# A change to a kernel

A Trainium2 kernel in Tile. Each change is traced through the code before it is run; then its result is given, and at the end why.

## The inputs

From the reference program:

~~~python
D_MODEL = 1024
BATCH = 1
SEQ = 2048
DEPTH = 2
DEC_BATCH = 8
DEC_SEQ = 8
PAST_LEN = 4096
PAGE_SIZE = 128
N_A = DEPTH // 2
N_B = DEPTH - N_A
D_RNN = D_MODEL
N_RNN_BLOCKS = 8
RNN_BLOCK = D_RNN // N_RNN_BLOCKS
CONV_W = 4
RGLRU_C = 8.0
N_HEADS = 16
HEAD_DIM = D_MODEL // N_HEADS
D_ATTN = N_HEADS * HEAD_DIM
Q_BLOCK = 128
EPS = 1e-6
kernel_name = "hawk_fox_yoco_step"
_drawn_inputs = setup_inputs
def setup_inputs(seed: int = 0) -> dict:
    key = jax.random.key(seed)
    ks = list(jax.random.split(key, 32))
    f32 = jnp.float32
    n_pages = PAST_LEN // PAGE_SIZE
    n_used = DEC_BATCH * n_pages
    n_pool = n_used + n_used // 4
    nrm = lambda k, s, sc: jax.random.normal(k, s, f32) * sc
    x_prompt = nrm(ks[0], (BATCH, SEQ, D_MODEL), 1.0)
    x_sample = nrm(ks[1], (DEC_BATCH, DEC_SEQ, D_MODEL), 1.0)
    b_f = jax.random.uniform(ks[2], (N_HEADS,), f32, 1.0, 6.0)
    cache_k = nrm(ks[3], (n_pool, PAGE_SIZE, N_HEADS, HEAD_DIM), 1.0)
    cache_v = nrm(ks[4], (n_pool, PAGE_SIZE, N_HEADS, HEAD_DIM), 1.0)
    cache_logf = jax.nn.log_sigmoid(nrm(ks[5], (n_pool, PAGE_SIZE, N_HEADS), 1.0) + b_f)
    state_rnn = nrm(ks[6], (N_A, DEC_BATCH, D_RNN), 0.5)
    state_conv = nrm(ks[7], (N_A, DEC_BATCH, CONV_W - 1, D_RNN), 1.0)
    page_table = jax.random.permutation(ks[8], n_pool)[:n_used].reshape(DEC_BATCH, n_pages).astype(jnp.int32)
    p_lam = jax.random.uniform(ks[9], (N_A, D_RNN), f32, 0.9, 0.999)
    return {
        "x_prompt": x_prompt,
        "x_sample": x_sample,
        "cache_k": cache_k,
        "cache_v": cache_v,
        "cache_logf": cache_logf,
        "state_rnn": state_rnn,
        "state_conv": state_conv,
        "page_table": page_table,
        "a_pre_norm": 1.0 + nrm(ks[10], (N_A, D_MODEL), 0.05),
        "a_post_norm": 1.0 + nrm(ks[11], (N_A, D_MODEL), 0.05),
        "a_w_in": nrm(ks[12], (N_A, D_MODEL, 2 * D_RNN), D_MODEL ** -0.5),
        "a_conv_w": nrm(ks[13], (N_A, CONV_W, D_RNN), CONV_W ** -0.5),
        "a_conv_b": nrm(ks[14], (N_A, D_RNN), 0.02),
        "a_w_ga": nrm(ks[15], (N_A, N_RNN_BLOCKS, RNN_BLOCK, RNN_BLOCK), RNN_BLOCK ** -0.5),
        "a_b_ga": nrm(ks[16], (N_A, D_RNN), 0.1),
        "a_w_gx": nrm(ks[17], (N_A, N_RNN_BLOCKS, RNN_BLOCK, RNN_BLOCK), RNN_BLOCK ** -0.5),
        "a_b_gx": nrm(ks[18], (N_A, D_RNN), 0.1),
        "a_lambda": jnp.log(p_lam) - jnp.log1p(-p_lam),
        "a_w_out": nrm(ks[19], (N_A, D_RNN, D_MODEL), D_RNN ** -0.5),
        "kv_norm": 1.0 + nrm(ks[20], (D_MODEL,), 0.05),
        "w_kv": nrm(ks[21], (D_MODEL, 2 * D_ATTN + N_HEADS), D_MODEL ** -0.5),
        "b_f": b_f,
        "b_pre_norm": 1.0 + nrm(ks[22], (N_B, D_MODEL), 0.05),
        "b_post_norm": 1.0 + nrm(ks[23], (N_B, D_MODEL), 0.05),
        "b_w_in": nrm(ks[24], (N_B, D_MODEL, 2 * D_ATTN), D_MODEL ** -0.5),
        "b_w_out": nrm(ks[25], (N_B, D_ATTN, D_MODEL), D_ATTN ** -0.5),
    }
def setup_inputs(seed=0):
    import zlib
    import numpy as np
    out = dict(_drawn_inputs(seed))
    spreads = {}
    factors = {}
    for name, (base, spread) in spreads.items():
        noise = np.random.default_rng([zlib.crc32(name.encode()), seed]).standard_normal(out[name].shape)
        drawn = base * np.exp(spread * noise) if base else spread * noise
        out[name] = __import__('jax').numpy.asarray(drawn.astype(out[name].dtype))
    for name, factor in factors.items():
        out[name] = (out[name] * factor).astype(out[name].dtype)
    return out
~~~

## The kernel

This version passes the check below. Parts that the changes do not touch are left out, as marked.

~~~python
from contextlib import ExitStack
from itertools import islice
import concourse.bass as bass
import concourse.tile as tile
from concourse import mybir
from concourse.bass import ds
from concourse.masks import make_identity
from concourse._compat import with_exitstack
F32 = mybir.dt.float32
F32R = mybir.dt.float32r
I32 = mybir.dt.int32
AF = mybir.ActivationFunctionType
ALU = mybir.AluOpType
AX = mybir.AxisListType
PSUM = bass.MemoryType.PSUM
DRAM = bass.MemoryType.DRAM
P = 128
D = 1024
KB = 8
SEQ = 2048
DB = 8
DS = 8
NSAMP = DB * DS
H = 16
HD = 64
NPG = 32
NPOOL = 320
NEG = -1.0e30
# ... lines 29 to 40 left out
FIRST = 2
# ... lines 42 to 45 left out
NQ = 5
class Turns:
    def __init__(self, nc, pattern):
        table = {"V": nc.vector, "G": nc.gpsimd, "A": nc.scalar}
        self.engines = [table[c] for c in pattern]
        self.i = 0
    def __call__(self):
        e = self.engines[self.i % len(self.engines)]
        self.i += 1
        return e
def f(ap):
    return ap.bitcast(F32)
@with_exitstack
def tile_hawk_fox(
    ctx: ExitStack,
    tc: tile.TileContext,
    x_prompt, x_sample, cache_k, cache_v, cache_logf, state_rnn, state_conv, page_table,
# ... lines 63 to 65 left out
):
    nc = tc.nc
    V, A, G, T, S = nc.vector, nc.scalar, nc.gpsimd, nc.tensor, nc.sync
    def cp(eng, out, in_):
        if eng is A:
            A.copy(out, in_)
        elif eng is G:
            G.tensor_scalar(out, in_, 1.0, 0.0, op0=ALU.mult, op1=ALU.add)
        else:
            V.tensor_copy(out, in_)
    def tt(eng, out, a, b, op):
        eng.tensor_tensor(out, a, b, op=op)
# ... lines 78 to 87 left out
    class SC:
        def __init__(self, i, t0, n, width):
            self.i, self.t0 = i, t0
            self.samp = NSAMP if i == 0 else 0
            self.cols = self.samp + n
            self.g0 = 0 if i == 0 else NSAMP + t0
# ... lines 94 to 97 left out
            self.mh = max(w for _, w in self.groups)
            self.tiles = [(0, NSAMP, True, 0)] if i == 0 else []
            self.tiles += [(self.samp + j, P, False, t0 + j) for j in range(0, n, P)]
    def super_chunks(sizes, width):
        assert sum(sizes) == SEQ
        return [SC(i, sum(sizes[:i]), n, width) for i, n in enumerate(sizes)]
    sca, scb = super_chunks(CHUNKS_A, 384), super_chunks(CHUNKS_B, 512)
    dram = ctx.enter_context(tc.tile_pool(name="dram", bufs=1, space=DRAM))
    def dt_(name, shape):
        return dram.tile(shape, F32, name=name, tag=name)
    for s in sca:
        s.oh, s.ol = ({c0: dt_(f"o{x}{s.i}_{c0}", [D, C]) for c0, C in s.groups} for x in "hl")
    xh_d, xl_d = dt_("xhd", [D, CHUNKS_B[2]]), dt_("xld", [D, CHUNKS_B[2]])
    og_d = [dt_(f"ogd{qc}", [D, 512]) for qc in range(SEQ // 512)]
    x1s_d = dt_("x1s", [NSAMP, D])
    x1_d = dt_("x1", [SEQ, D])
    kth_d, ktl_d = dt_("kth", [D, SEQ]), dt_("ktl", [D, SEQ])
    qth_d, qtl_d = dt_("qth", [D, SEQ]), dt_("qtl", [D, SEQ])
    sg_d = dt_("sgd", [D, SEQ])
# ... lines 117 to 123 stand in the diff
    def ct(name, shape, dtype=F32):
        return const.tile(shape, dtype, name=name, tag=name)
    ident = ct("ident", [P, P])
    make_identity(nc, ident)
    ones = ct("ones", [P, P])
    G.memset(ones[:, :], 1.0)
    gv = ct("gv", [P, KB, 43])
    hb_ga, hb_gx = ct("hb_ga", [P, KB]), ct("hb_gx", [P, KB])
    nsp4, psp4 = ct("nsp4", [P, KB]), ct("psp4", [P, KB])
    bfB = ct("bfB", [P, H])
    wfh, wfl = ct("wfh", [P, KB, H], F32R), ct("wfl", [P, KB, H], F32R)
    halo = ct("halo", [P, KB, 3])
    G.memset(halo[:, :, :], 0.0)
    hcar = ct("hcar", [P, KB])
# ... lines 138 to 140 left out
    st_s = ct("st_s", [P, KB, 32])
    st_p = ct("st_p", [P, KB, 4])
    sgs = ct("sgs", [P, KB, NSAMP])
    oTs = ct("oTs", [P, KB, NSAMP])
    pt1 = ct("pt1", [1, DB * NPG], I32)
    S.dma_start(pt1[:, :], page_table.rearrange("b p -> (b p)").rearrange("(o n) -> o n", o=1))
    def sbuf(es, name, side=None):
        return es.enter_context(tc.tile_pool(name=name, bufs=1, side=side, reuse_waits="tile"))
    def banks(es, name, n):
        return es.enter_context(tc.tile_pool(name=name, bufs=n, space=PSUM, reuse_waits="tile"))
# ... lines 151 to 156 left out
    def rsqrt(ss, m, scale, post=None, w=1):
        mt, y, t = (small.tile([P, 4], F32, name=f"nr_{c}", tag=f"nr_{c}")[:m, :w] for c in "myt")
        V.tensor_scalar(mt, ss, scale, EPS, op0=ALU.mult, op1=ALU.add)
        V.tensor_scalar(y.bitcast(I32), mt.bitcast(I32), -0.5, RSQRT_MAGIC, op0=ALU.mult, op1=ALU.add)
        for it in range(3):
# ... lines 162 to 167 left out
            if it == 2 and post is not None:
# ... lines 169 to 185 left out
        V.tensor_scalar(out, out, 2.0, 0.0, op0=ALU.mult, op1=ALU.add)
    lin = ExitStack()
    psum["dec"] = banks(ctx, "psd", 2)
    psum["mm"] = banks(lin, "mm0", 6)
    def prologue():
        with tc.tile_pool(name="pro", bufs=1, side="right") as pro:
            rows = pro.tile([43, D], F32, name="rows")
            S.dma_start(rows[0:1, :], a_pre_norm)
            S.dma_start(rows[1:5, :], a_conv_w[0])
            S.dma_start(rows[5:6, :], a_conv_b)
            S.dma_start(rows[6:7, :], a_b_ga)
            S.dma_start(rows[7:8, :], a_b_gx)
            S.dma_start(rows[8:9, :], a_lambda)
            S.dma_start(rows[9:10, :], kv_norm.rearrange("(o d) -> o d", o=1))
            S.dma_start(rows[10:11, :], b_pre_norm)
            S.dma_start(rows[11:35, :], state_conv[0].rearrange("b j d -> (b j) d"))
            S.dma_start(rows[35:43, :], state_rnn[0])
            tp = mmp()
            for k in range(KB):
                T.transpose(tp[:, k * 43:(k + 1) * 43], rows[:, k * P:(k + 1) * P], ident[:43, :43])
            V.tensor_copy(gv[:, :, :].rearrange("p k c -> p (k c)"), tp[:, :KB * 43])
# ... lines 207 to 209 left out
            e = pro.tile([P, KB], F32, name="sp_e")
            sp = pro.tile([P, KB], F32, name="sp_l")
            V.scalar_tensor_tensor(e[:, :], lam, -1.0, lam, op0=ALU.mult, op1=ALU.max)
            A.activation(e[:, :], e[:, :], AF.Exp, scale=-1.0)
            log1p_into(pro, sp[:], e[:], [P, KB])
            V.tensor_scalar(e[:, :], lam, -1.0, 0.0, op0=ALU.mult, op1=ALU.max)
            tt(V, sp[:, :], sp[:, :], e[:, :], ALU.add)
            V.tensor_scalar(nsp4[:, :], sp[:, :], -4.0, 0.0, op0=ALU.mult, op1=ALU.add)
            V.tensor_scalar(psp4[:, :], sp[:, :], 4.0, 0.0, op0=ALU.mult, op1=ALU.add)
            S.dma_start(bfB[:, :], b_f.rearrange("(o h) -> o h", o=1).broadcast_to([P, H]))
            wf = pro.tile([P, KB, H], F32, name="wf")
            S.dma_start(wf[:, :, :], w_kv[:, 2 * D:2 * D + H].rearrange("(k p) m -> p k m", p=P))
            tt(V, wf[:, :, :], wf[:, :, :], gv[:, :, 9:10].to_broadcast([P, KB, H]), ALU.mult)
            V.tensor_copy(wfh[:, :, :], wf[:, :, :])
            tt(V, wfl[:, :, :], wf[:, :, :], f(wfh[:, :, :]), ALU.subtract)
            S.dma_start(nc_d[:, 3, :].rearrange("h (r c) -> h r c", c=P), ones[:H, :].unsqueeze(1).to_broadcast([H, SEQ // P, P]))
    def cache_sums(pro):
# ... lines 227 to 232 left out
        for b4 in range(2):
# ... lines 234 to 248 left out
            cs = pro.tile([P, H, P], F32, name="cs", tag="cs", bufs=1)
# ... lines 250 to 266 left out
    class Later:
        def __init__(self):
            self.t, self.q = 0, []
        def after(self, d, fn):
            self.q.append((self.t + d, fn))
        def tick(self):
            self.t += 1
            due = [fn for t, fn in self.q if t <= self.t]
            self.q = [e for e in self.q if e[0] > self.t]
            for fn in due:
                fn()
# ... lines 278 to 281 left out
    def evac_pair(ph, pl, ps, engh=None, engl=None):
# ... lines 283 to 299 left out
    class Weights:
# ... lines 301 to 303 left out
        def fetch(self):
            kh = len(self.st)
            st = wpool["st"].tile([P, 4, 256], F32, name="wst", tag="wst", bufs=wpool["ns"])
# ... lines 307 to 310 left out
        def split(self):
            kh = len(self.t)
            wh, wl = wtile(4)
            st = self.st[kh]
# ... lines 315 to 346 left out
    class Out:
# ... lines 348 to 353 left out
        def fetch(self):
            j, q = divmod(len(self.raw), 4)
            if j < 2:
                raw = wpool["st"].tile([P, 2, 512], F32, name="wst", tag="wst", bufs=wpool["ns"])
                S.dma_start(raw[:, :, :], self.src[q * 256:(q + 1) * 256, j * 512:(j + 1) * 512].rearrange("(k p) m -> p k m", p=P))
                self.raw.append(raw)
        def split(self, n):
            while len(self.t) < n:
# ... lines 362 to 365 left out
                    wh, wl = (self.pool.tile([P, 2, 512], F32R, name=f"wo{x}{i}")[:, :, :] for x in "hl")
                raw = self.raw[i]
# ... lines 368 to 438 left out
    def phase_a1(s, xh, xl, a0, feed, wk, out, then, begin):
# ... lines 440 to 442 left out
        def front(n, c0, C, ups, us, up, W):
            so = sm if c0 == 0 else 0
# ... lines 445 to 486 left out
        def scan(n, c0, C, a, w, ti, tg):
            so = sm if c0 == 0 else 0
# ... lines 489 to 523 left out
        for n in range(KB):
# ... lines 525 to 532 left out
            for gi, (c0, C) in enumerate(s.groups):
                while covered < c0 + C:
                    covered = next(a0)
                so = sm if c0 == 0 else 0
# ... lines 537 to 579 left out
    def states(s, pool):
        for st, cnt, done in ((st_s, 32, s.i == 0), (st_p, 4, s is sca[-1])):
            if not done:
                continue
            for j in range(2):
                so = pool.tile([32, 512], F32, name="so", tag="so")
# ... lines 586 to 596 left out
    def phase_a2(s, out, pool, put):
# ... lines 598 to 630 left out
        def finish(i):
            col, m, samp, tok = s.tiles[i]
            xt = lds[i][2]
            dst = put(s.g0 + col)
            if len(dst) == 3:
                turn(xt, m, *dst)
            else:
                th = pool.tile([P, KB, P], F32R, name="thT", tag="thT")
                tl = pool.tile([P, KB, P], F32R, name="tlT", tag="tlT")
# ... lines 640 to 660 left out
    def logf(s, x, pool):
        xh, xl = x
        sm, mx, nt = s.samp, s.cols, len(s.tiles)
        zf = pool.tile([H, mx], F32, name="zf", tag="zf")
        for c0, nn in s.groups:
            ps = tpp("z")
            mm3(ps[:H, :nn], lambda k: wfh[:, k, :], lambda k: wfl[:, k, :],
                lambda k: xh[:, k, c0:c0 + nn], lambda k: xl[:, k, c0:c0 + nn], KB)
            V.tensor_copy(zf[:, c0:c0 + nn], ps[:H, :nn])
            yield
        zps = tpp("zt")
        for i, (col, m, samp, tok) in enumerate(s.tiles):
            T.transpose(zps[:m, i * H:(i + 1) * H], zf[:, col:col + m], ident[:H, :H])
# ... lines 674 to 678 left out
        for i, (col, m, samp, tok) in enumerate(s.tiles):
            tt(V, z[:m, i, :], zps[:m, i * H:(i + 1) * H], bfB[:m, :], ALU.add)
        yield
        V.scalar_tensor_tensor(e[:], z[:], -1.0, z[:], op0=ALU.mult, op1=ALU.max)
        A.activation(e[:], e[:], AF.Exp, scale=-1.0)
        yield
        log1p_into(pool, lf[:], e[:], [P, nt, H])
        V.tensor_scalar(z[:], z[:], 1.0, 0.0, op0=ALU.mult, op1=ALU.min)
        tt(V, lf[:], z[:], lf[:], ALU.subtract)
        yield
        cf = pool.tile([H, mx], F32, name="cf", tag="cf")
        for i, (col, m, samp, tok) in enumerate(s.tiles):
            S.dma_start(lfs_flat if samp else lfp_flat[tok:tok + m], lf[:m, i, :])
        pts = [t for t in enumerate(s.tiles) if not t[1][2]]
        n4 = 0
        for g0 in range(0, len(pts), 4):
            grp = pts[g0:g0 + 4]
            ps = tpp("lt")
            for j, (i, (col, m, samp, tok)) in enumerate(grp):
                T.transpose(ps[:H, j * P:(j + 1) * P], lf[:, i, :], ident[:, :])
# ... lines 699 to 704 left out
            yield
        V.tensor_scalar(cf[:, :n4], cf[:, :n4], -1.0, 0.0, op0=ALU.mult, op1=ALU.add)
        for j in range(3):
            c = pool.tile([H, mx], F32R, name="cpart", tag="zf")
            V.tensor_copy(c[:, :n4], cf[:, :n4])
            S.dma_start(nc_d[:, j, s.t0:s.t0 + n4], f(c[:, :n4]))
            if j < 2:
                tt(V, cf[:, :n4], cf[:, :n4], f(c[:, :n4]), ALU.subtract)
            yield
        if sm:
            sample_c(pool, lf)
    def phase_b(s, x, feed, nk, early):
        xh, xl = x
        sm, nt = s.samp, len(s.tiles)
        with ExitStack() as es:
            pool = sbuf(es, f"b_{s.i}")
            forget = iter(()) if early else logf(s, x, pool)
            def keys(grp, cc, fb):
                w = len(grp) * P
                ps = tpp("kt")
                for j, (kf, tok) in enumerate(grp):
                    T.transpose(ps[:, j * P:(j + 1) * P], kf[:, fb * P:(fb + 1) * P], ident[:, :])
                th = pool.tile([P, 512], F32R, name="kth", tag="fth", bufs=2)
                tl = pool.tile([P, 512], F32R, name="ktl", tag="ftl", bufs=2)
                evac_pair(th[:, :w], tl[:, :w], ps[:, :w])
                r0 = cc * 256 + fb * P
                tk = grp[0][1]
                S.dma_start(kth_d[r0:r0 + P, tk:tk + w], f(th[:, :w]))
                S.dma_start(ktl_d[r0:r0 + P, tk:tk + w], f(tl[:, :w]))
            def token_major(kind, cc):
# ... lines 735 to 737 left out
                for i, (col, m, samp, tok) in enumerate(s.tiles):
                    ps = mmp("kv")
                    mm3(ps[:m, :256], lambda k: xh[:, k, col:col + m], lambda k: xl[:, k, col:col + m],
                        W.h(0, 256), W.l(0, 256), KB)
                    kf = pool.tile([P, 256], F32, name="kf", tag="kf", bufs=nk)
                    A.copy(kf[:m, :], ps[:m, :256])
                    sl = slice(cc * 256, (cc + 1) * 256)
                    dst = (ks_flat if samp else kp_flat[tok:tok + m]) if isk else (vs_flat if samp else vp_flat[tok:tok + m])
                    S.dma_start(dst[:, sl], kf[:m, :])
                    if samp:
                        S.dma_start((ks_d if isk else vs_d)[:, sl], kf[:m, :])
                        known.add((kind, cc))
                    elif isk:
                        kfs.append((kf, tok))
                        if len(kfs) == 4 or i == nt - 1:
                            for fb in range(2):
                                later.after(2 + fb, lambda grp=kfs, cc=cc, fb=fb: keys(grp, cc, fb))
# ... lines 755 to 757 left out
                    later.tick()
# ... lines 759 to 764 left out
                    yield 24 * 109
            def feature_major(kind, cc):
                W = feed.take()
                for fb in range(2):
                    r = cc * 2 + fb
                    for c0, nn in s.groups:
                        ps = mmp("qg")
                        mm3(ps[:, :nn], W.h(fb * P, (fb + 1) * P), W.l(fb * P, (fb + 1) * P),
                            lambda k: xh[:, k, c0:c0 + nn], lambda k: xl[:, k, c0:c0 + nn], KB)
                        so = sm if c0 == 0 else 0
                        pt = s.t0 + c0 + so - sm
                        w = nn - so
                        if kind == "q":
                            th = pool.tile([P, 512], F32R, name="qth", tag="fth", bufs=2)
                            tl = pool.tile([P, 512], F32R, name="qtl", tag="ftl", bufs=2)
                            A.mul(th[:, :nn], ps[:, :nn], 0.125)
                            V.scalar_tensor_tensor(tl[:, :nn], ps[:, :nn], 0.125, f(th[:, :nn]),
                                                   op0=ALU.mult, op1=ALU.subtract)
# ... lines 783 to 792 stand in the diff
                            V.scalar_tensor_tensor(tg[:, :nn], tg[:, :nn], 1.0, ps[:, :nn], op0=ALU.add, op1=ALU.mult)
                            S.dma_start(sg_d[r * P:(r + 1) * P, pt:pt + w], tg[:, so:nn])
                            if so:
                                cp(G, sgs[:, r, :], tg[:, :so])
                        later.tick()
                        next(forget, None)
                        feed.fetch()
                        if fb == 1 or c0 > 0:
                            feed.split()
                            feed.fetch()
                        yield 24 * nn * 0.42
            for kind, cc in B_ORDER:
                yield from (token_major if kind in "kv" else feature_major)(kind, cc)
            later.flush()
            for _ in forget:
                pass
    def sample_c(pool, lf):
        lb = pool.tile([NSAMP, NSAMP], F32, name="lb")
        G.memset(lb[:, :], 1.0)
        lb3 = lb[:, :].rearrange("p (b q) -> p b q", b=DB)
        G.affine_select(lb3, lb3, pattern=[[-DS, DB], [0, DS]], compare_op=ALU.is_ge, fill=0.0, base=0,
                        channel_multiplier=1)
        G.affine_select(lb3, lb3, pattern=[[DS, DB], [1, DS]], compare_op=ALU.is_ge, fill=0.0, base=0,
                        channel_multiplier=-1)
        ps = mmp("cn")
        T.matmul(ps[:NSAMP, :H], lb[:, :], lf[:NSAMP, 0, :], start=True, stop=True)
        cn = pool.tile([NSAMP, H], F32, name="cn")
        V.tensor_copy(cn[:, :], ps[:NSAMP, :H])
        S.dma_start(cn_d[:, :], cn[:, :])
    def drain(gen):
        for _ in gen:
            pass
    def chain(*gens):
        for g in gens:
            yield from g
    class Side:
        def __init__(self, gen):
            self.gen, self.spent, self.live = gen, 0.0, True
        def upto(self, cost):
            while self.live and self.spent < cost:
                try:
                    self.spent += next(self.gen)
                except StopIteration:
                    self.live = False
        def along(self, gen, share, n=None):
            start, cost = self.spent, 0.0
            for c in islice(gen, n):
                cost += c
# ... lines 841 to 853 stand in the diff
        amask = pool.tile([P, 4], F32, name="amask")
        G.memset(amask[:, :], 0.0)
        for q in range(4):
# ... lines 857 to 868 stand in the diff
                regs = nc.values_load_multi_w_load_instructions(
                    pt1[0:1, b * NPG + g * 8:b * NPG + g * 8 + 8], engines=[SP], min_val=0, max_val=NPOOL - 1)[1]
# ... lines 871 to 964 stand in the diff
            m1 = pool.tile([64, 1], F32, name="dm1", tag="dm1")
            V.reduce_max(m1[:, :], mp[:64, :P], axis=AX.X)
            md = pool.tile([64, 64], F32, name="dmd", tag="dmd")
            V.tensor_scalar(md[:, :], ident[:64, :64], m1[:, 0:1], 0.0, op0=ALU.mult, op1=ALU.add)
            yield HOP
            T.matmul(mp[:, 256:320], ones[:64, :], md[:, :], start=True, stop=True)
            mb = pool.tile([P, 64], F32, name="dmb", tag="dmb")
            V.tensor_copy(mb[:, :], mp[:, 256:320])
            tt(V, sx[:, :, :], sx[:, :, :], mb[:, :].unsqueeze(1).to_broadcast([P, NP1, 64]), ALU.subtract)
            yield HOP
            A.activation(sx[:, :, :], sx[:, :, :], AF.Exp)
            yield HOP
            sm_ = pool.tile([P, 64], F32, name="dsm", tag="dsm")
            V.tensor_reduce(sm_[:, :], sx[:, :, :].rearrange("p n x -> p x n"), axis=AX.X, op=ALU.add)
            yield HOP
            rb = pool.tile([P, 64], F32, name="drb", tag="drb")
            def total(sm_=sm_, rb=rb):
                sp = bank("dsum")
                T.matmul(sp[:, :64], ones[:, :], sm_[:, :], start=True, stop=True)
                V.reciprocal(rb[:, :], sp[:, :64])
            op, sx_ = bank("dO"), sx
            def products(i, n, raw, r):
                for d in range(n):
                    for a in range(2):
# ... lines 989 to 1012 stand in the diff
                A.copy(ob[:, :], op[:, :256])
                def pick():
                    sp = bank("dres")
                    for pr in range(4):
                        T.matmul(sp[:, pr * 16:(pr + 1) * 16], ob[:, pr % 2 * P:(pr % 2 + 1) * P], sel[:, pr * 16:(pr + 1) * 16],
                                 start=True, stop=True)
                    for h2 in range(2):
                        hp = slice(h2 * 64, (h2 + 1) * 64)
                        pv = sp[hp, :64].rearrange("p (r h q) -> p r h q", r=4, h=2)
                        rv = rb[hp, :].rearrange("p (r h q) -> p r h q", r=4, h=2)
                        tt(V, oTs[hp, hg * 4:(hg + 1) * 4, b * DS:(b + 1) * DS], pv[:, :, h2, :], rv[:, :, h2, :], ALU.mult)
                dl.after(1, pick)
            dl.after(1, result)
        dl.flush()
    def attention(es):
        pool = sbuf(es, "att")
# ... lines 1029 to 1031 left out
        G.affine_select(maskb[:, :], maskb[:, :], pattern=[[-1, 512]], compare_op=ALU.is_ge, fill=NEG, base=384,
                        channel_multiplier=1)
        qbs, vvs = [], []
        for i in range(NQ):
            qb = pool.tile([68, 512], F32R, name=f"qbt{i}")
            G.memset(f(qb[64:68, :]), 1.0)
            qbs.append(qb)
        sel = pool.tile([16, 4, P], F32R, name="sel16")
        sel4 = pool.tile([4, P], F32R, name="sel4")
        for h2 in range(2):
            tt(V, sel[:, :, h2 * HD:(h2 + 1) * HD], ident[:16, h2:8:2].unsqueeze(2).to_broadcast([16, 4, HD]),
               ident[:16, 8 + h2:16:2].unsqueeze(2).to_broadcast([16, 4, HD]), ALU.add)
            tt(V, sel4[:, h2 * HD:(h2 + 1) * HD], ident[:4, h2:h2 + 1].to_broadcast([4, HD]),
               ident[:4, 2 + h2:3 + h2].to_broadcast([4, HD]), ALU.add)
        for i in range(2):
            vvs.append(pool.tile([P, 16, HD], F32, name=f"vvt{i}"))
        units = [(h, qc) for h in range(H) for qc in ((0, 1, 2, 3) if h % 2 == 0 else (3, 2, 1, 0))]
        heads, qas, mxs, oTs_, sgt = {}, {}, {}, {}, {}
        def load_head(h):
            hr = slice(h * HD, (h + 1) * HD)
            ka = pool.tile([P, SEQ], F32R, name="ka", tag="ka", bufs=2)
            kb = pool.tile([68, SEQ], F32R, name="kb", tag="kb", bufs=2)
# ... lines 1054 to 1061 left out
        def load_unit(u):
            h, qc = units[u]
            assert u < done[2] + NQ
            hr, qs = slice(h * HD, (h + 1) * HD), slice(qc * 512, (qc + 1) * 512)
            qa = pool.tile([P, 512], F32R, name="qa", tag="qa", bufs=NQ)
            S.dma_start(f(qbs[u % NQ][0:64, :]), qth_d[hr, qs])
# ... lines 1068 to 1070 left out
        def top(u, j, ck):
            h, qc = units[u]
            kb, qb = heads[h][1], qbs[u % NQ]
            if (j, ck) == (0, 0):
                mxs[u] = small.tile([P, 4, 4], F32, name="mxs", tag="mxs")
            mx = mxs[u]
            w = 512 if ck < qc else (j + 1) * P
            ps = ps3.tile([P, 512], F32, name="sx", tag="sx", bufs=2)
            T.matmul(ps[:, :w], qb[0:67, j * P:(j + 1) * P], kb[0:67, ck * 512:ck * 512 + w], start=True, stop=True)
            if ck < qc:
                V.reduce_max(mx[:, j, ck:ck + 1], ps[:, :w], axis=AX.X)
            else:
                V.tensor_tensor_reduce(ps[:, :w], ps[:, :w], maskb[:, 512 - w:], scale=1.0, scalar=NEG,
                                       op0=ALU.add, op1=ALU.max, accum_out=mx[:, j, ck:ck + 1])
            if j == 3 and ck == qc:
                later.after(1, lambda: tops(u))
        def tops(u):
            h, qc = units[u]
            m = small.tile([P, 4], F32, name="mrow", tag="mrow")
            V.tensor_reduce(m[:, :], mxs.pop(u)[:, :, :qc + 1], axis=AX.X, op=ALU.max)
            def row():
                ps = ps3.tile([P, 512], F32, name="mps", tag="sx", bufs=2)
                T.transpose(ps[:4, :P], m[:, :], ident[:, :])
                m4 = pool.tile([4, P], F32R, name="m4", tag="m4")
                A.mul(m4[:, :], ps[:4, :P], -1.0)
                S.dma_start(f(qbs[u % NQ][67:68, :]).rearrange("o (j p) -> o j p", j=4), f(m4[:, :]))
            later.after(1, row)
        accs, a_l = [], Turns(nc, ADD)
        def finish(u, ops, acc):
            h, qc = units[u]
            pr, h2 = divmod(h, 2)
# ... lines 1102 to 1104 left out
            if h2 == 0:
                oTs_[qc] = pool.tile([P, 512], F32, name="oT", tag="oT", bufs=5)
            oT = oTs_[qc][h2 * HD:(h2 + 1) * HD, :]
            A.copy(oT, ops[0:HD, :])
            lo = P if qc == 0 else 0
            tt(V, oT[:, lo:], oT[:, lo:], ops[HD:, lo:], ALU.add)
            accs.append((qc, acc))
            if len(accs) == 4 or h == H - 1:
                later.after(2, lambda todo=accs[:]: total(h2, sums, todo))
                accs.clear()
            if u >= len(units) - 4:
                later.after(5, lambda oT=[oTs_[qc]]: norm(pr, sums, qc, 1, oT))
            elif u % 8 == 7:
                later.after(5, lambda oT=[oTs_[c] for c in range(4)]: norm(pr, sums, 0, 4, oT))
        def total(h2, sums, todo):
            ps = ps3.tile([P, 512], F32, name="tot", tag="sx", bufs=2)
            for qc, acc in todo:
                T.matmul(ps[qc * 32:(qc + 1) * 32, :], ones[:, :32], acc[:, :], start=True, stop=True)
            cs = pool.tile([P, 512], F32, name="cs", tag="cs")
            rows = slice(0, P) if len(todo) == 4 else slice(qc * 32, (qc + 1) * 32)
            A.copy(cs[rows, :], ps[rows, :])
            for qc, acc in todo:
                j = qc * 2 + h2
# ... lines 1128 to 1167 left out
        tick = 0
        advance(-1)
        for _ in range(3):
# ... lines 1171 to 1174 left out
        for u, (h, qc) in enumerate(units):
            for k in range(nks[u]):
                ka, kb = heads[h]
                qa, qb = qas[u], qbs[u % NQ]
                lo = max(0, k - qc * 4) * P
                ks = slice(k * P, (k + 1) * P)
                ps = ps3.tile([P, 512], F32, name="st", tag="st", bufs=2)
# ... lines 1182 to 1216 left out
    rows = [(NSAMP, None, x1s_d[:, :], ys_flat)]
    rows += [(P, t, x1_d[t:t + P], yp_flat[t:t + P]) for t in range(SEQ - P, -1, -P)]
    proj = {}
    def project_ready(es):
# ... lines 1221 to 1224 left out
        with ExitStack() as st:
# ... lines 1226 to 1228 left out
            for i in range(8):
                yield 2000
                out.split(i + 1)
    def project(es):
        bpostB, out = proj["g"], proj["out"]
        pool, nb = sbuf(es, "proje", "right"), 1
        raws, lds, xs = {}, {}, {}
        def load(i):
            if i >= lim:
                return
            m, t, res, _ = rows[i]
            og = pool.tile([P, KB, P], F32, name="ogT", tag="ogT", bufs=nb)
            if t is None:
# ... lines 1242 to 1246 left out
            raws[i], xs[i] = og, x1
        def split(i):
            if i >= lim:
                return
            m = rows[i][0]
            og = raws.pop(i)
            oh = pool.tile([P, KB, P], F32R, name="ohT", tag="ohT", bufs=nb)
            ol = pool.tile([P, KB, P], F32R, name="olT", tag="olT", bufs=nb)
            cp(A, oh[:, :, :m], og[:, :, :m])
            tt(V, ol[:, :, :m], og[:, :, :m], f(oh[:, :, :m]), ALU.subtract)
            lds[i] = oh, ol
        def post(i, yps):
            m, t, res, dst = rows[i]
            x1 = xs.pop(i)
# ... lines 1261 to 1263 left out
            for j in range(2):
                sl = slice(j * 512, (j + 1) * 512)
                V.scalar_tensor_tensor(y[:m, sl], yps[j][:m, :], r[:m, 0:1], bpostB[:m, sl], op0=ALU.mult, op1=ALU.mult)
                tt(V if i == len(rows) - 1 and j == 1 else G, y[:m, sl], y[:m, sl], x1[:m, sl], ALU.add)
                if i == len(rows) - 1:
                    S.dma_start(dst[:, sl], y[:m, sl])
            if i < len(rows) - 1:
                S.dma_start(dst, y[:m, :])
        for first, lim in ((0, EARLY), (EARLY, len(rows))):
            if first:
                yield
                pool, nb = sbuf(es, "proj"), 2
# ... lines 1276 to 1279 left out
            for i in range(first, lim):
                yps = []
                for j in range(2):
                    ps = mmp("y") if first else psum["dec"].tile([P, 512], F32, name="y", tag="d", bufs=2)
                    out.product(ps, rows[i][0], j, *lds[i])
                    yps.append(ps)
# ... lines 1286 to 1291 left out
    a_in = [[(0, a_w_in[0, :, n * P:(n + 1) * P]), (P, a_w_in[0, :, D + n * P:D + (n + 1) * P])] for n in range(KB)]
    b_cols = {"k": (w_kv, 0, 9), "v": (w_kv, D, 9), "q": (b_w_in[0], 0, 10), "g": (b_w_in[0], D, 10)}
    b_in = [([(0, src[:, c0 + c * 256:c0 + (c + 1) * 256])], g) for kind, c in B_ORDER for src, c0, g in [b_cols[kind]]]
    def recur(s, a0, todo, out, then, begin):
        with ExitStack() as ek:
# ... lines 1297 to 1299 left out
            feed = Feed([(a_in[n],) for n in range(KB)])
# ... lines 1301 to 1306 left out
    def shared(s, x, nk, early=False):
        with ExitStack() as es:
            wpool["st"], wpool["ns"] = sbuf(es, f"wb_{s.i}"), 1
# ... lines 1310 to 1312 left out
            yield from phase_b(s, x, feed, nk, early)
    def steps(gen, n):
        for _ in range(n):
            next(gen)
    es0, es1, xe0, te0, wo = (ExitStack() for _ in range(5))
# ... lines 1318 to 1322 left out
    def turn0():
        es0.close()
        a2.append(phase_a2(sca[0], out, sbuf(te0, "a2_0", "right"), lambda g: (*x0, g)))
# ... lines 1326 to 1330 left out
    turns = [(b, hg) for b in range(DB) for hg in range(2)]
    wslots[:] = [w for w in wslots if w[0] is wkept]
    gen = shared(scb[0], x0, 9, True)
    steps(gen, 6)
    te0.close()
    stage.close()
    done = 6
    for make, name in ((lambda p: logf(scb[0], x0, p), "z_0"), (cache_sums, "past")):
        with ExitStack() as es:
            for _ in make(sbuf(es, name, "right")):
                steps(gen, 1)
                done += 1
# ... lines 1343 to 1349 stand in the diff
    wst = sbuf(stage, "stage2", "right")
    a01 = Norm0(sca[1], sbuf(es1, "a0_1", "right"))
    todo = a01.norm(3)
    drain(gen)
    xe0.close()
    wpool["st"], wpool["ns"] = wst, 2
    wslots.append((wst, 3))
    xe1, te1, wo = ExitStack(), ExitStack(), ExitStack()
    out = Out(a_w_out[0], 4)
    x1, a2 = [], []
    lim, end = scb[1].g0, scb[1].g0 + scb[1].cols
    def turn1():
        es1.close()
        a2.append(phase_a2(sca[1], out, sbuf(te1, "a2_1", "right"),
                           lambda g: (*x1, g - lim) if g < end else (g - end,)))
        out.place(sbuf(wo, "wo_1", "right"))
    recur(sca[1], a01, todo, out, turn1, lambda: next(a2[0]))
    xpool = sbuf(xe1, "xb1")
    x1.extend(alloc_x(xpool, scb[1].cols))
    drain(a2[0])
    wo.close()
    wslots[:] = [w for w in wslots if w[0] is wkept]
    gen = shared(scb[1], x1, 9)
    steps(gen, 6)
    te1.close()
# ... lines 1375 to 1381 stand in the diff
    share = SHARE * (16 - FIRST) * TURN / (1024 / 128 * 24 * 4112 * 0.42 + 950000)
    side.along(gen, share)
    x2 = alloc_x(xpool, scb[2].cols)
    for t, d in zip(x2, (xh_d, xl_d)):
        for j in range(4):
            S.dma_start(f(t[:, :, j * P:(j + 1) * P]), d[:, j * P:(j + 1) * P].rearrange("(k p) t -> p k t", p=P))
    side.along(shared(scb[2], x2, 9), share)
    xe1.close()
    wkeep.close()
    lin.close()
    psum["att"] = banks(att, "psa", 6)
    side.along(attention(att), share)
    side.upto(1e12)
# ... lines 1395 to 1400 left out
_INS = ["x_prompt", "x_sample", "cache_k", "cache_v", "cache_logf", "state_rnn", "state_conv", "page_table",
# ... lines 1402 to 1405 left out
def build(inputs):
# ... lines 1407 to 1409 left out
    from concourse import mybir as _mybir
    nc = _bacc.Bacc("TRN2", target_bir_lowering=False, num_devices=1)
    arrays, args = {}, []
    for name in _INS:
        a = _np.ascontiguousarray(inputs[name])
        arrays[f"in_{name}_dram"] = a
        args.append(nc.dram_tensor(f"in_{name}_dram", a.shape, _mybir.dt.from_np(a.dtype), kind="ExternalInput").ap())
    for i, shape in enumerate(_OUTS):
        args.append(nc.dram_tensor(f"out_{i}_dram", shape, F32, kind="ExternalOutput").ap())
# ... lines 1419 to 1421 left out
def kernel(**inputs):
    from concourse.bass_utils import run_bass_kernel_spmd as _run
# ... lines 1424 to 1426 left out
~~~

## The check

Each version is built for the chip and then run in the instruction-level simulator with its race detector on. The run must end, and the outputs must be finite and agree with the reference within bounds. A version can fail by a data race, a semaphore race, a deadlock, NaN or inf, wrong values, a read of memory that it has not written, or a refusal by the build. The simulator fills memory that was never written with NaN and refuses most reads of bytes that still belong to an earlier tile. Tile gives a tile its slot at its first write; tiles of one tag take their slots in the order in which the code first writes them, while other ready work may be reordered; a deadlock over slots is found when the kernel is built.

## Change 1, to the kernel above

~~~diff
--- before.py
+++ after.py
@@ -117,7 +117,7 @@
     v_d = dt_("vd", [SEQ, D])
     nc_d = dt_("ncd", [H, 4, SEQ])
     ks_d, vs_d = dt_("ksd", [NSAMP, D]), dt_("vsd", [NSAMP, D])
-    qs_d = dt_("qsd", [2, DB, 32, 4, KB, DS])
+    qs_d = dt_("qsd", [DB, 32, 4, KB, DS])
     c_d = dt_("cd", [DB, 2, P, NPG, 8])
     cn_d = dt_("cnd", [NSAMP, H])
     const = ctx.enter_context(tc.tile_pool(name="const", bufs=1))
@@ -783,10 +783,11 @@
                             S.dma_start(qth_d[r * P:(r + 1) * P, pt:pt + w], f(th[:, so:nn]))
                             S.dma_start(qtl_d[r * P:(r + 1) * P, pt:pt + w], f(tl[:, so:nn]))
                             if so:
-                                for hl, t in ((0, th), (1, tl)):
-                                    for qd in range(4):
-                                        S.dma_start(qs_d[hl, :, :, qd, r, :].rearrange("b j q -> j b q"),
-                                                    f(t[qd * 32:(qd + 1) * 32, :so]).rearrange("j (b q) -> j b q", b=DB))
+                                qf = pool.tile([P, NSAMP], F32, name="qf", tag="qf")
+                                A.mul(qf[:, :], ps[:, :so], 0.125)
+                                for qd in range(4):
+                                    S.dma_start(qs_d[:, :, qd, r, :].rearrange("b j q -> j b q"),
+                                                qf[qd * 32:(qd + 1) * 32, :].rearrange("j (b q) -> j b q", b=DB))
                         else:
                             tg = pool.tile([P, 512], F32, name="tgb", tag="tgb", bufs=2)
                             A.activation(tg[:, :nn], ps[:, :nn], AF.Tanh, scale=0.5)
@@ -841,13 +842,12 @@
                 self.upto(start + cost * share)
     NP1 = NPG + 1
     SP = mybir.EngineType.SP
-    k_l = Turns(nc, "VG")
-    QK, PV, HOP = 900.0, 255.0, 300.0
+    QK, PV, HOP = 700.0, 255.0, 300.0
     TURN = 16 * QK + 33 * PV + 10 * HOP
     known = set()
-    def decode(es, turns, nraw, nktr, nk, nsx):
+    def decode(es, turns, nraw, nktr, nsx):
         pool = sbuf(es, "dec", "right")
-        maskN = pool.tile([P, DS], F32, name="maskN")
+        maskN = pool.tile([32, DS], F32, name="maskN")
         G.memset(maskN[:, :], 0.0)
         G.affine_select(maskN[:, :], maskN[:, :], pattern=[[1, DS]], compare_op=ALU.is_ge, fill=NEG, base=0,
                         channel_multiplier=-1)
@@ -857,12 +857,11 @@
             G.memset(amask[q * 32:(q + 1) * 32, q:q + 1], 1.0)
         sel = pool.tile([P, 64], F32, name="sel")
         tt(V, sel[:, :], ident[:, 0:64], ident[:, 64:128], ALU.add)
-        qst = pool.tile([P, 4, 4, P], F32R, name="qst")
-        G.memset(f(qst[:, :, :, :]), 0.0)
+        qw = pool.tile([P, 4, 4, 32], F32, name="qw")
         last, qbs = [], {}
         def bank(name):
             return psum["dec"].tile([P, 512], F32, name=name, tag="d", bufs=2)
-        def pages(cache, rows, b, hg, g):
+        def pages(cache, b, hg, g):
             with ExitStack() as order:
                 if len(last) >= 2:
                     order.enter_context(tc.issue_after(last[-2]))
@@ -871,94 +870,105 @@
             out = []
             for t in range(2):
                 raw = pool.tile([P, 4, 512], F32, name="raw", tag="raw", bufs=nraw)
-                for i in range(4):
-                    d = S.dma_start(raw[:, i, :], cache[ds(regs[t * 4 + i], 1), :, hg * 8:(hg + 1) * 8, :]
-                                    .rearrange("o k h d -> (o k) (h d)"))
-                out.append((raw, 4))
+                for i in (0, 2, 1, 3):
+                    page = cache[ds(regs[t * 4 + i], 1), :, hg * 8:(hg + 1) * 8, :]
+                    if cache is cache_k:
+                        d = S.dma_start(raw[i * 32:(i + 1) * 32, :, :], page.rearrange("o (a i) h d -> i (o a) (h d)", a=4))
+                    else:
+                        d = S.dma_start(raw[:, i, :], page.rearrange("o k h d -> (o k) (h d)"))
+                out.append(raw)
             last.append(d.ins)
-            if g == 3:
-                assert known >= {("k" if rows is ks_d else "v", hg * 2 + c) for c in range(2)}
-                raw = pool.tile([P, 4 if nraw > 2 else 1, 512], F32, name="raw", tag="raw" if nraw > 2 else "rawn", bufs=nraw if nraw > 2 else 1)
-                G.memset(raw[:, 0, :], 0.0)
-                S.dma_start(raw[:DS, 0, :], rows[b * DS:(b + 1) * DS, hg * 512:(hg + 1) * 512])
-                out.append((raw, 1))
             return out
+        def new_rows(rows, b, hg):
+            assert known >= {("k" if rows is ks_d else "v", hg * 2 + c) for c in range(2)}
+            raw = pool.tile([32, 512], F32, name="rawn", tag="rawn", bufs=2)
+            G.memset(raw[:, :], 0.0)
+            S.dma_start(raw[:DS, :], rows[b * DS:(b + 1) * DS, hg * 512:(hg + 1) * 512])
+            return raw
         def fetch_q(b):
-            qb = [pool.tile([P, 4, KB, DS], F32R, name=f"qb{hl}", tag=f"qb{hl}", bufs=2) for hl in range(2)]
-            for hl in range(2):
-                for a in range(4):
-                    S.dma_start(f(qb[hl][a * 32:(a + 1) * 32]), qs_d[hl, b])
-            qbs[b] = qb
+            qb = qbs[b] = pool.tile([P, 4, KB, DS], F32, name="qb", tag="qb", bufs=2)
+            for a in range(4):
+                S.dma_start(qb[a * 32:(a + 1) * 32], qs_d[b])
         def place_q(b, hg, pr):
-            qb = qbs[b]
-            qv = qst[:, pr].rearrange("p x (a h l q) -> p x a h l q", a=4, h=2, l=2)
-            for h2 in range(2):
-                for hl in range(2):
-                    G.tensor_tensor(
-                        qv[:, h2 * 2:h2 * 2 + 2, :, h2, hl, :],
-                        f(qb[hl][:, h2 * 2:h2 * 2 + 2, hg * 4 + pr, :]).unsqueeze(2).to_broadcast([P, 2, 4, DS]),
-                        amask[:, :].unsqueeze(1).unsqueeze(3).to_broadcast([P, 2, 4, DS]), op=ALU.mult)
+            G.tensor_tensor(
+                qw[:, pr].rearrange("p x (m q) -> p x m q", m=4),
+                qbs[b][:, :, hg * 4 + pr, :].unsqueeze(2).to_broadcast([P, 4, 4, DS]),
+                amask[:, :].unsqueeze(1).unsqueeze(3).to_broadcast([P, 4, 4, DS]), op=ALU.mult)
         def fetch_c(b, hg):
-            ctl = pool.tile([P, NP1, 8], F32, name="ctl", tag="ctl")
-            S.dma_start(ctl[:, :NPG, :], c_d[b, hg])
-            G.memset(ctl[:, NPG, :], 0.0)
-            S.dma_start(ctl[:DS, NPG, :], cn_d[b * DS:(b + 1) * DS, hg * 8:(hg + 1) * 8])
-            return ctl
+            ctl = pool.tile([P, NPG, 8], F32, name="ctl", tag="ctl")
+            S.dma_start(ctl[:, :, :], c_d[b, hg])
+            ctn = pool.tile([32, 8], F32, name="ctn", tag="ctn")
+            G.memset(ctn[:, :], 0.0)
+            S.dma_start(ctn[:DS, :], cn_d[b * DS:(b + 1) * DS, hg * 8:(hg + 1) * 8])
+            return ctl, ctn
         fetch_q(turns[0][0])
-        ctl = fetch_c(*turns[0])
+        ctl, ctn = fetch_c(*turns[0])
         for pr in range(4):
             place_q(*turns[0], pr)
         dl = Later()
         for it, (b, hg) in enumerate(turns):
             sx = pool.tile([P, NP1, 64], F32, name="sx", tag="sx", bufs=nsx)
-            gmx = pool.tile([P, 4, 64], F32, name="gmx", tag="gmx")
-            def prep(raws, npg, pr):
-                cs = slice(pr * P, (pr + 1) * P)
-                ktr = pool.tile([P, 9, P], F32, name="ktr", tag="ktr", bufs=nktr)
-                kth = pool.tile([P, 9, P], F32R, name="dkth", tag="dkth", bufs=nk)
-                ktl = pool.tile([P, 9, P], F32R, name="dktl", tag="dktl", bufs=nk)
-                o = 0
-                for raw, n in raws:
-                    V.transpose(ktr[:, o:o + n, :], raw[:, :n, cs])
-                    o += n
-                cp(A, kth[:, :npg, :], ktr[:, :npg, :])
-                tt(k_l(), ktl[:, :npg, :], ktr[:, :npg, :], f(kth[:, :npg, :]), ALU.subtract)
-                return kth, ktl
-            def scores(g, pr, npg, kth, ktl):
+            gmx = pool.tile([P, 2, 64], F32, name="gmx", tag="gmx")
+            def scores(g, pp, kt):
                 sp = bank("dS")
-                for x in range(4):
-                    xs = slice(x * 32, x * 32 + 32)
-                    T.matmul(sp[:, :npg * 32], qst[:, pr, x, :], kth[:, :npg, xs], start=(x == 0), stop=False)
-                    T.matmul(sp[:, :npg * 32], qst[:, pr, x, :], ktl[:, :npg, xs], start=False, stop=(x == 3))
-                dl.after(1, lambda: merge(g, pr, npg, sp))
-            def merge(g, pr, npg, sp):
-                st = pool.tile([P, 9, 32], F32, name="dst", tag="dst", bufs=2)
-                V.transpose(st[:, :npg, :].rearrange("p n x -> p (n x)"), sp[:, :npg * 32])
-                sv = st[:, :npg, :].rearrange("p n (h l q) -> p n h l q", h=2, l=2)
-                so = sx[:, g * 8:g * 8 + npg, pr * 16:(pr + 1) * 16].rearrange("p n (h q) -> p n h q", h=2)
-                tt(V, so, sv[:, :, :, 0, :], sv[:, :, :, 1, :], ALU.add)
-                if pr == 3:
-                    sg_ = sx[:, g * 8:g * 8 + npg, :].rearrange("p n (h q) -> p n h q", h=8)
-                    tt(G, sg_, sg_, ctl[:, g * 8:g * 8 + npg, :].unsqueeze(3).to_broadcast([P, npg, 8, DS]), ALU.subtract)
-                    if npg > 8:
-                        sn = sx[:, NPG, :].rearrange("p (h q) -> p h q", h=8)
-                        tt(G, sn, sn, maskN[:, :].unsqueeze(1).to_broadcast([P, 8, DS]), ALU.add)
-                    dl.after(1, lambda: V.tensor_reduce(
-                        gmx[:, g, :], sx[:, g * 8:g * 8 + npg, :].rearrange("p n x -> p x n"), axis=AX.X, op=ALU.max))
-            for g in range(4):
-                raws = pages(cache_k, ks_d, b, hg, g)
-                npg = sum(n for _, n in raws)
-                for pr in range(4):
-                    kth, ktl = prep(raws, npg, pr)
-                    dl.after(2, lambda g=g, pr=pr, npg=npg, kth=kth, ktl=ktl: scores(g, pr, npg, kth, ktl))
-                    dl.tick()
-                    yield QK
-            vraws = [pages(cache_v, vs_d, b, hg, 0)]
+                for h in range(4):
+                    for x in range(2):
+                        blk = (h * 2 + x) * 32
+                        for a in range(4):
+                            T.matmul(sp[a * 32:(a + 1) * 32, h * P:(h + 1) * P], qw[:, pp * 2 + h // 2, h % 2 * 2 + x, :],
+                                     kt[:, :, a, blk:blk + 32], start=(x == 0), stop=(x == 1))
+                dl.after(1, lambda: merge(g, pp, sp))
+            def merge(g, pp, sp):
+                st = pool.tile([P, 512], F32, name="dst", tag="dst", bufs=2)
+                V.transpose(st[:, :], sp[:, :])
+                pg = slice(g * 16, (g + 1) * 16)
+                tt(G, sx[:, pg, pp * 32:(pp + 1) * 32].rearrange("p n (h q) -> p h n q", h=4),
+                   st[:, :].rearrange("p (h n q) -> p h n q", h=4, n=16),
+                   ctl[:, pg, pp * 4:(pp + 1) * 4].rearrange("p n h -> p h n").unsqueeze(3).to_broadcast([P, 4, 16, DS]),
+                   ALU.subtract)
+                if pp == 1:
+                    dl.after(1, lambda: V.tensor_reduce(gmx[:, g, :], sx[:, g * 16:NP1 if g else 16, :].rearrange("p n x -> p x n"),
+                                                        axis=AX.X, op=ALU.max))
+            def new_scores(raw, sx=sx, ctn=ctn):
+                G.memset(sx[:, NPG, :], NEG)
+                kx = pool.tile([32, 512], F32, name="kx", tag="kx")
+                V.transpose(kx[:, :], raw[:, :])
+                def scores():
+                    sp = bank("dS")
+                    for h in range(8):
+                        for x in range(2):
+                            blk = (h * 2 + x) * 32
+                            T.matmul(sp[:32, h * 32:(h + 1) * 32], qw[:32, h // 2, h % 2 * 2 + x, :], kx[:, blk:blk + 32],
+                                     start=(x == 0), stop=(x == 1))
+                    dl.after(1, lambda: merge_new(sp))
+                def merge_new(sp):
+                    st = pool.tile([32, 256], F32, name="dsn", tag="dsn")
+                    V.transpose(st[:, :], sp[:32, :256])
+                    sn = sx[:32, NPG, :].rearrange("p (h q) -> p h q", h=8)
+                    tt(G, sn, st[:, :].rearrange("p (h x) -> p h x", h=8)[:, :, :DS],
+                       ctn[:, :].unsqueeze(2).to_broadcast([32, 8, DS]), ALU.subtract)
+                    tt(G, sn, sn, maskN[:, :].unsqueeze(1).to_broadcast([32, 8, DS]), ALU.add)
+                dl.after(1, scores)
+            rown = new_rows(ks_d, b, hg)
+            for g in range(2):
+                kts = [pool.tile([P, 4, 4, 256], F32, name="ktr", tag="ktr", bufs=nktr) for _ in range(2)]
+                for n in range(4):
+                    if n % 2 == 0:
+                        raws = pages(cache_k, b, hg, g * 2 + n // 2)
+                    for pp in range(2):
+                        V.transpose(kts[pp][:, n], raws[n % 2][:, :, pp * 256:(pp + 1) * 256])
+                        if n == 3:
+                            dl.after(1 + pp, lambda g=g, pp=pp, kt=kts[pp]: scores(g, pp, kt))
+                        if (g, n, pp) == (1, 0, 0):
+                            new_scores(rown)
+                        dl.tick()
+                        yield QK
+            vraws = [pages(cache_v, b, hg, 0)]
             while dl.q:
                 dl.tick()
                 yield HOP
             mx = pool.tile([P, 64], F32, name="dmx", tag="dmx")
-            V.tensor_reduce(mx[:, :], gmx[:, :, :].rearrange("p g x -> p x g"), axis=AX.X, op=ALU.max)
+            tt(V, mx[:, :], gmx[:, 0, :], gmx[:, 1, :], ALU.max)
             yield HOP
             mp = bank("dm")
             T.transpose(mp[:64, :P], mx[:, :], ident[:, :])
@@ -989,24 +999,28 @@
                         c = ((i + d) % 2 * 2 + a) * 32
                         T.matmul(op[c:c + 32, :256], sx_[:, i + d, a * 32:(a + 1) * 32], raw[:, r + d, a * 256:(a + 1) * 256],
                                  start=(i + d < 2), stop=(i + d >= NP1 - 2))
+            def new_products(raw):
+                for a in range(2):
+                    T.matmul(op[a * 32:(a + 1) * 32, :256], sx_[:32, NPG, a * 32:(a + 1) * 32], raw[:, a * 256:(a + 1) * 256],
+                             start=False, stop=True)
             nxt = turns[it + 1] if it + 1 < len(turns) else None
-            i = 0
+            rown = new_rows(vs_d, b, hg)
             for g in range(4):
-                for raw, npg in (vraws[0] if g == 0 else pages(cache_v, vs_d, b, hg, g)):
-                    for r in range(0, npg, 2):
-                        n = min(2, npg - r)
-                        dl.after(2, lambda i=i, n=n, raw=raw, r=r: products(i, n, raw, r))
+                for t, raw in enumerate(vraws[0] if g == 0 else pages(cache_v, b, hg, g)):
+                    for r in (0, 2):
+                        i = g * 8 + t * 4 + r
+                        dl.after(2, lambda i=i, raw=raw, r=r: products(i, 2, raw, r))
                         if i == 2:
                             total()
                         if nxt and i == 4:
                             if nxt[1] == 0:
                                 fetch_q(nxt[0])
-                            ctl = fetch_c(*nxt)
-                        if nxt and i >= 16 and i % 4 == 0 and i < 32:
+                            ctl, ctn = fetch_c(*nxt)
+                        if nxt and i >= 16 and i % 4 == 0:
                             place_q(nxt[0], nxt[1], (i - 16) // 4)
-                        i += n
                         dl.tick()
-                        yield n * PV
+                        yield 2 * PV
+            dl.after(2, lambda raw=rown: new_products(raw))
             dl.flush()
             def result(op=op, rb=rb, b=b, hg=hg):
                 ob = pool.tile([P, 256], F32, name="ob", tag="ob")
@@ -1343,7 +1357,7 @@
     steps(gen, max(0, 41 - done))
     done = max(done, 41)
     dec = ExitStack()
-    side = Side(decode(dec, turns[:FIRST], 3, 2, 2, 1))
+    side = Side(decode(dec, turns[:FIRST], 2, 2, 1))
     side.along(gen, FIRST * TURN / 320000 * SHARE0, 184 - done - LEFT)
     side.upto(1e12)
     dec.close()
@@ -1375,7 +1389,7 @@
     stage.close()
     dec, att, last = ExitStack(), ExitStack(), ExitStack()
     def beside():
-        yield from decode(dec, turns[FIRST:], 3, 2, 3, 2)
+        yield from decode(dec, turns[FIRST:], 3, 2, 2)
         dec.close()
         yield from project_ready(last)
     side = Side(beside())
~~~

### Trace

**Step 1. The diff, hunk by hunk.**
- `qs_d` loses its leading axis of 2.
- The q store writes a new `qf` [128, 64] F32 tile by `A.mul`, then four DMAs.
- `k_l` goes, QK becomes 700, `decode` loses `nk`, `maskN` shrinks to 32 partitions.
- `qst` becomes `qw` [P,4,4,32] F32.
- `pages` loads K with page i in partition quadrant i. New rows move to `new_rows`, tag `rawn`, bufs 2.
- `fetch_q`, `place_q` and `fetch_c` take the new layouts; `ctn` is new.
- Scores: `ktr` [P,4,4,256], two slots; banks `dS`; `merge`, `new_scores`, `gmx` [P,2,64].
- Products: full pages, then `new_products`.
- Call sites: nraw 2 and nktr 2 for the first decode, 3 and 2 for the second.

**Step 2. Queries.** Is every byte of `qs_d` written under the new index? In `qs_d[:, :, qd, r, :]`, r runs 0..7, qd 0..3, and `qf[qd*32:(qd+1)*32, :]` is 32 by (8, 8). `so` is 64 in group 0 of chunk 0, so `qf` is filled by `A.mul(qf[:, :], ps[:, :so], 0.125)`. Feature r*128 + qd*32 + j lands at [b, j, qd, r, q]. `fetch_q` copies `qs_d[b]` into each of the four quadrants. Every element has a writer.

`place_q` makes qw[p, pr, x, m*8+q] = qb[p, x, hg*4+pr, q] * amask[p, m]. `amask` is 1 only where p lies in quadrant m. All three operands are [P,4,4,8] in SBUF, which GpSimd may touch.

**Step 3. K layout.** `"o (a i) h d -> i (o a) (h d)"` puts token a*32+i of page m at partition m*32+i, row a. The destination is raw[m*32:(m+1)*32, :, :], shape [32,4,512], and the source has the same shape; partitions step in dim 0 only. `V.transpose(kts[pp][:, n], raws[n % 2][:, :, pp*256:(pp+1)*256])` works in 32×32 blocks, as the Trainium skill's VectorE page states. So kt[m*32+dd, n, a, blk+i] holds dimension blk+dd of that token. For g=0, n=0 the pages are 0..3; for g=0, n=3, t=1 of the second `pages` call gives 12..15; for g=1, n=3, 28..31. This agrees with page g*16+n*4+m.

**Step 4. Score matmuls.** For h=0, x=0, a=0: stationary qw[:, pp*2, 0, :] is [128,32], moving kt[:, :, 0, 0:32] is [128,4,32], output sp[0:32, 0:128]. For h=3, x=1, a=3 the query index is pp*2+1, x=3, and blk is 224. That is head 3, second half: consistent with qd = h2*2+x.

Could one `start` destroy another open group? The Trainium skill's PSUM page says a first matmul clears bits over the bank for the quadrants it writes, not data. In quadrant a the order is (h,0), (h,1), then (h+1,0): head h is complete before the next clear. The four `a` outputs are different quadrants. Nothing is lost.

The result is sp[a*32+m*8+q, h*128+n*32+i]. `V.transpose(st, sp)` gives st[a*32+i, h*128+n*32+m*8+q], exactly `"p (h n q) -> p h n q"` with n=16. All 512 columns and all four quadrants were written. `merge` then runs on GpSimd from `st` in SBUF, not from PSUM.

**Step 5. New keys.** Are rows 8..31 or 32..127 stale? `G.memset(raw[:, :], 0.0)` precedes the 8-row DMA, and `ctn` is also zeroed first. `G.memset(sx[:, NPG, :], NEG)` covers all partitions, then rows 0..31 are overwritten and `maskN` adds NEG wherever q < p. Hence rows 8 and above vanish in the exponential. `qw[:32, ...]` has m=0 in columns 0..7 and zeros elsewhere, and `[:, :, :DS]` picks m=0. `merge_new` reads sp[:32, :256], all written by 8 heads × 32 columns. Finite and defined.

**Step 6. Delays.** Does the g=1 maximum run before row NPG is written? `new_scores` is called at (1,0,0), its matmuls go out in that tick, and `merge_new` in the next. The g=1 reduction follows `merge(1,1)`, after n=3. `while dl.q` drains before `mx` reads both halves of `gmx`. The closures over `ctl` and `sx` are finished by then; `ctl, ctn` are replaced only at i==4 of the V loop.

**Step 7. Slots of `ktr`.** At g=0, n=3, pp=0, the delay is 1, so `scores(0,0)` is emitted in that tick. At pp=1 the delay is 2, so it comes in the tick of (1,0,0). The new kts[0] is first written at (1,0,0), after `scores(0,0)`; the new kts[1] at (1,0,1), after `scores(0,1)`. The two slots suffice.

**Step 8. Slots of `raw` with two buffers.** In the K loop, both tiles are transposed before the next `pages`. In the V loop, product i=6 has delay 2 and is emitted in the tick of i=8, after `pages` for g=1 has written its second tile into the same slot. Is that a cycle? Product 6 reads the old tile, `sx_` and `op`; it needs nothing from the waiting DMA or anything behind it on SP. The DMA waits for PE, and PE waits for neither. No cycle closes. `rawn` alternates K and V rows over two slots, each consumed within its half turn.

**Step 9. Products.** i runs 0..30 by 2. Parity 0 uses quadrants 0 and 1, parity 1 uses 2 and 3. Stop is `i + d >= 31`, so page 31 closes parity 1. Row 32 is parity 0: `new_products` writes op[a*32...] with stop=True. After i=30, its delay 2 puts it one tick behind product 30 in the flush. The output follows the group it belongs to.

The contraction here is 32 rows, against 128 before, in one bank. The PSUM page warns about different row tiles in one bank. The 128-row matmul occupies row group 0 too, so the two cannot run side by side, and the TensorE page says MATMULs start and end in program order. This does not collide.

**Step 10. The moved assert.** `new_rows(ks_d, b, hg)` now asserts `known` at the start of a turn, formerly in g==3. `along` advances `gen` one step before the first decode step, with at least 41 steps done. `B_ORDER`, `SHARE0` and `CHUNKS_B` are left out. The share formula suggests 1024 prompt tokens in chunk 0, so 9 token tiles per unit and probably 3 groups. If q came first, 24 steps, then k0 from 25, k1 would be known at 34. The order cannot be read; this remains a risk of a build refusal. V's assert is also earlier, by three groups. The second decode starts after `drain(gen)`, when all entries are known.

**Step 11. Space.** First decode, changed tags before: 8192+4096+24576+9216+18432+2304+1024 = 67840 bytes. After: 2048+2048+16384+32768+4096+512+2048+1024+4096+32 = 65056. The second falls from 77056 to 73248. `qf` adds 256 bytes to the b_0 pool, whose total cannot be formed.

**Step 12. Weighing.** No printed line shows a fault. Layouts, accumulation groups and delays agree. The riskiest new access is `new_products` joining an open group with 32 rows, closed by the PE order and `dl.after(2, lambda raw=rown: new_products(raw))` placed behind product 30. The unseen unit order behind the earlier assert keeps some doubt. The forecast is a pass.

Verdict before the run: it passes the check (chance of passing: 80 in 100).

### Result

The version passed the check.

## Why change 1 passed

A near version was refused by the build:

~~~text
ValueError: Not enough space for pool "dec" with 83.375 kb per partition, max_allocated=0 in MemoryType.SB. There was 79.53125 kb per partition left
  Pool allocated at kernel.py:148
  line 1438, in kernel: nc, arrays = build(inputs)
  line 1434, in build: tile_hawk_fox(tc, *args)
~~~

From that version to this one:

~~~diff
--- before.py
+++ after.py
@@ -1358,5 +1358,5 @@
     done = max(done, 41)
     dec = ExitStack()
-    side = Side(decode(dec, turns[:FIRST], 3, 2, 1))
+    side = Side(decode(dec, turns[:FIRST], 2, 2, 1))
     side.along(gen, FIRST * TURN / 320000 * SHARE0, 184 - done - LEFT)
     side.upto(1e12)
@@ -1390,5 +1390,5 @@
     dec, att, last = ExitStack(), ExitStack(), ExitStack()
     def beside():
-        yield from decode(dec, turns[FIRST:], 3, 3, 2)
+        yield from decode(dec, turns[FIRST:], 3, 2, 2)
         dec.close()
         yield from project_ready(last)
~~~

The place that the message shows to be tight is the SBUF of the first decode, which stands beside the live `b_0` pool. The change makes `ktr` [P, 4, 4, 256], 16384 bytes a slot and 32768 for two. It also adds `rawn` (4096), `kx` (2048) and `dsn` (1024).

Summing every tag of `decode` with three `raw` slots, two `ktr` and one `sx`, small tiles padded to 32 bytes, gives 85376 bytes. That is exactly the message's 83.375 kb, so the refused pool is the one from `side = Side(decode(dec, turns[:FIRST], 3, 2, 1))`. Only 79.53125 kb, or 81440 bytes, were left.

`side = Side(decode(dec, turns[:FIRST], 2, 2, 1))` drops one 8192-byte `raw` slot. The pool becomes 77184 bytes, 75.375 kb, and fits with 4256 bytes to spare.

The kernel before the change kept three `raw` slots there, and its smaller K tiles protected it: two `ktr`, `dkth` and `dktl` slots of 4608 bytes each made a pool of 80000 bytes.

The rule, that a pool must fit in what is left per partition, comes from the message. Two `raw` slots also suffice in order: both K tiles are transposed before the next `pages`, and a V load that waits for product 6 holds up nothing product 6 needs. The pass is the simulator's; a chip run is not run.

The trace in hindsight. The forecast was right. Step 11 came nearest to the deciding matter: its sums 67840 and 65056 recount correctly for the tags listed, and the whole pool goes from 80000 to 77184 bytes, the further 32 being `ctl`. The fall outweighs the 256 bytes of `qf`. The step did not form the total, and the free space was not printed; step 12 named `new_products` as the riskiest place instead. Step 8 correctly closed the other side of two `raw` slots. Step 10 rested on left-out lines (`B_ORDER`, `SHARE0`, `CHUNKS_B`) and a guessed chunk size; the result settles that the earlier asserts hold and that the pool fits.

To carry over. When a rewrite enlarges one tag of a pool that opens beside other live pools, add up all its tags at each call's buffer counts and compare with the old total; here one `raw` slot decided whether it fit.
